# A change to a kernel

A Trainium2 kernel in Tile. Each change is traced through the code before it is run; then its result is given, and at the end why.

## The inputs

From the reference program:

~~~python
D_MODEL = 1024
BATCH = 1
SEQ = 512
DEPTH = 2
GRID_W = 64
CTX_LEN = 256
N_MIXERS = 4
HEAD_DIM = 64
GQA_HEADS = 16
GQA_KV_HEADS = 4
CONV_WIDTH = 31
DIFF_HEADS = 8
DIFF_V_DIM = 2 * HEAD_DIM
SWA_HEADS = 16
SWA_KV_HEADS = 4
WINDOW = 128
Q_BLOCK = 128
D_FF = 4 * D_MODEL
ROPE_THETA = 10000.0
EPS = 1e-6
NEG_INF = -1e30
kernel_name = 'hybrid_interleaved_dit_prefix_trunk'
_drawn_inputs = setup_inputs
def setup_inputs(seed: int = 0) -> dict:
    key = jax.random.key(seed)
    ks = iter(jax.random.split(key, 48))
    D = D_MODEL
    def nrm(shape, scale):
        return jax.random.normal(next(ks), shape, jnp.float32) * scale
    def gain(shape):
        return 1.0 + nrm(shape, 0.02)
    nA, nB, nC, nD = (_n_layers_of(m) for m in range(N_MIXERS))
    gqa_w = (GQA_HEADS + 2 * GQA_KV_HEADS) * HEAD_DIM
    swa_w = (SWA_HEADS + 2 * SWA_KV_HEADS) * HEAD_DIM
    return {
        'x': nrm((BATCH, SEQ, D), 1.0),
        'c': nrm((BATCH, D), 1.0),
        'ctx': nrm((BATCH, CTX_LEN, D), 1.0),
        'c_ctx': nrm((D,), 1.0),
        'norm1_g': gain((DEPTH, D)),
        'norm2_g': gain((DEPTH, D)),
        'mod_w': nrm((DEPTH, D, 6 * D), 0.5 * D ** -0.5),
        'mod_b': nrm((DEPTH, 6 * D), 0.02),
        'mlp_up': nrm((DEPTH, D, D_FF), D ** -0.5),
        'mlp_down': nrm((DEPTH, D_FF, D), D_FF ** -0.5),
        'gqa_w_qkv': nrm((nA, D, gqa_w), D ** -0.5),
        'gqa_q_g': gain((nA, HEAD_DIM)),
        'gqa_k_g': gain((nA, HEAD_DIM)),
        'gqa_w_o': nrm((nA, GQA_HEADS * HEAD_DIM, D), (GQA_HEADS * HEAD_DIM) ** -0.5),
        'conv_w_pw1': nrm((nB, D, 2 * D), D ** -0.5),
        'conv_b_pw1': nrm((nB, 2 * D), 0.02),
        'conv_w_dw': nrm((nB, CONV_WIDTH, D), CONV_WIDTH ** -0.5),
        'conv_b_dw': nrm((nB, D), 0.02),
        'conv_ln_g': gain((nB, D)),
        'conv_ln_b': nrm((nB, D), 0.02),
        'conv_w_pw2': nrm((nB, D, D), D ** -0.5),
        'conv_b_pw2': nrm((nB, D), 0.02),
        'diff_w_qkv': nrm((nC, D, 3 * DIFF_HEADS * DIFF_V_DIM), D ** -0.5),
        'diff_q_g': gain((nC, HEAD_DIM)),
        'diff_k_g': gain((nC, HEAD_DIM)),
        'diff_lam_q1': nrm((nC, HEAD_DIM), 0.1),
        'diff_lam_k1': nrm((nC, HEAD_DIM), 0.1),
        'diff_lam_q2': nrm((nC, HEAD_DIM), 0.1),
        'diff_lam_k2': nrm((nC, HEAD_DIM), 0.1),
        'diff_subln_g': gain((nC, DIFF_V_DIM)),
        'diff_w_o': nrm((nC, DIFF_HEADS * DIFF_V_DIM, D), (DIFF_HEADS * DIFF_V_DIM) ** -0.5),
        'swa_w_qkv': nrm((nD, D, swa_w), D ** -0.5),
        'swa_q_g': gain((nD, HEAD_DIM)),
        'swa_k_g': gain((nD, HEAD_DIM)),
        'swa_sink': nrm((nD, SWA_HEADS), 0.5),
        'swa_w_o': nrm((nD, SWA_HEADS * HEAD_DIM, D), (SWA_HEADS * HEAD_DIM) ** -0.5),
    }
def setup_inputs(seed=0):
    import zlib
    import numpy as np
    out = dict(_drawn_inputs(seed))
    spreads = {}
    factors = {'ctx': 5.129,
     'norm1_g': 8.0,
     'norm2_g': 4.345,
     'gqa_q_g': 8.0,
     'gqa_k_g': 8.0,
     'conv_b_pw1': 64.0,
     'conv_b_dw': 64.0,
     'conv_ln_g': 64.0,
     'conv_ln_b': 64.0,
     'conv_b_pw2': 64.0}
    for name, (base, spread) in spreads.items():
        noise = np.random.default_rng([zlib.crc32(name.encode()), seed]).standard_normal(out[name].shape)
        drawn = base * np.exp(spread * noise) if base else spread * noise
        out[name] = jnp.asarray(drawn.astype(out[name].dtype))
    for name, factor in factors.items():
        out[name] = (out[name] * factor).astype(out[name].dtype)
    return out
~~~

## The kernel

This version passes the check below. Parts that the changes do not touch are left out, as marked.

~~~python
from contextlib import ExitStack
import numpy as np
import concourse.bass as bass
import concourse.tile as tile
from concourse import mybir
from concourse._compat import with_exitstack
F32 = mybir.dt.float32
F32R = mybir.dt.float32r
AF = mybir.ActivationFunctionType
ALU = mybir.AluOpType
AX = mybir.AxisListType
PSUM = bass.MemoryType.PSUM
P = 128
D = 1024
NT = D // P
SEQ = 512
CTX = 256
DFF = 4096
HD = 64
NH = 16
NKV = 4
NKEY = CTX + SEQ
NKT = NKEY // P
TAPS = 31
PAD = TAPS // 2
EPS = 1e-6
NPH = 4
NGRP = D * NPH // P
NBLK = 7
SHUF = 2
OFFJ = 6
LASTD = 3
KVCUT = [2, 3, 4]
NU = 16
SPLIT = (3,)
POOLW = (11, 12, 13, 43, 44, 56)
WOT = ((4, 4, 0), (0, 0, 0))
FULL = [t for t in range(NKT) if t not in SPLIT]
B0 = 1
SHORT = (0, 1, 2, 4)
def taps_of(blocks):
    return [(NPH * sh + d + PAD, d, sh) for sh in range(-4, 5) for d in range(1 - NPH, NPH)
# ... lines 43 to 49 stand in the diff
    POFF[_n] = (_o, _w)
# ... lines 51 to 57 stand in the diff
    COFF[_n] = (_o, _w)
    _o += _w
NCST = _o
@with_exitstack
def trunk(ctx: ExitStack, tc: tile.TileContext, par, cst, xT, cT, modp, modt, wqkv, wo, up, down, pw1, wtoe, pw2, out):
    nc = tc.nc
    pers = ctx.enter_context(tc.tile_pool(name="pers", bufs=1))
    wraw = ctx.enter_context(tc.tile_pool(name="wraw", bufs=2))
    whl = ctx.enter_context(tc.tile_pool(name="whl", bufs=4))
    sm = ctx.enter_context(tc.tile_pool(name="sm", bufs=4))
    tp = ctx.enter_context(tc.tile_pool(name="tp", bufs=1))
    def tmp(n=512, dt=F32):
        return tp.tile([P, n], dt, tag="t", name="t", bufs=6)
    ps = ctx.enter_context(tc.tile_pool(name="ps", bufs=1, space=PSUM))
    rr = [0]
    def mm_bank():
        i = rr[0] % 5
        rr[0] += 1
        if i < 3:
            return ps.tile([P, 512], F32, tag="mm", name="mm", bufs=3)
        return ps.tile([P, 512], F32, tag="pv", name="pv", bufs=2)
    def sn_bank():
        return ps.tile([P, 512], F32, tag="sn", name="sn", bufs=3)
    def ms_bank():
        return ps.tile([P, 512], F32, tag="sn", name="sn", bufs=3)
    par_t = pers.tile([P, NPAR], F32, name="par_t")
    nc.sync.dma_start(par_t, par)
    def pcol(name, i=0, n=1):
        o, _ = POFF[name]
# ... lines 87 to 93 stand in the diff
    nc.vector.memset(inv_d, 1.0 / D)
    ones_r = pers.tile([P, P], F32R, name="ones_r")
    nc.scalar.copy(ones_r, ones)
    def act_set(name):
        tc.keep_in_program_order(nc.scalar.preload_act_table_set(name))
    act_set("natural_log_exp_and_others")
    sil = pers.tile([P, NT, 2], F32, name="sil")
    sil4 = pers.tile([P, NT * 4 + 96], F32R, name="sil4")
    nc.vector.memset(sil4[:, NT * 4:].bitcast(F32), 0.0)
    s4 = sil4[:, 0:NT * 4].rearrange("p (k q) -> p k q", q=4)
    cc = pcol("cc", 0, 16).rearrange("p (k q) -> p k q", q=2)
    nc.scalar.activation(sil, cc, AF.Exp, scale=-1.0)
    nc.vector.tensor_scalar(out=sil, in0=sil, scalar1=1.0, scalar2=None, op0=ALU.add)
    nc.vector.reciprocal(out=sil, in_=sil)
    nc.vector.tensor_tensor(out=sil, in0=sil, in1=cc, op=ALU.mult)
    nc.scalar.copy(s4[:, :, 0:2], sil)
    nc.vector.tensor_tensor(out=s4[:, :, 2:4], in0=sil, in1=s4[:, :, 0:2].bitcast(F32), op=ALU.subtract)
    hh, hl = [], []
    spare = [pers.tile([P, SEQ], F32, tag=f"{n}{j}", name="m2") for j in range(4, NT) for n in ("hh", "hl")]
    extra = [None, 0]
    def split_parts(raw, pos):
        res = []
        pool = whl
        if extra[0] is not None and pos < extra[1] and pos // 2 % 2 == 0:
            pool = extra[0]
        def part(i, eng=nc.gpsimd if pos in POOLW else nc.vector):
            hi = pool.tile([P, 1024], F32R, tag="whi", name="whi", bufs=4)
            lo = pool.tile([P, 1024], F32R, tag="wlo", name="wlo", bufs=4)
            r = raw[:, i * 1024:(i + 1) * 1024]
            nc.scalar.copy(hi, r)
            eng.tensor_tensor(out=lo, in0=r, in1=hi.bitcast(F32), op=ALU.subtract)
            res.append((hi, lo))
        def at(o, n):
            hi, lo = res[o // 1024]
            o %= 1024
            return hi[:, o:o + n], lo[:, o:o + n]
        return lambda *e: part(0, *e), lambda *e: part(1, *e), at
    def split(raw, pos):
        first, second, at = split_parts(raw, pos)
        first()
        second()
        return at
    wlist = []
# ... lines 137 to 161 left out
    wpos = [0]
    def w_load():
        raw = wraw.tile([P, 2048], F32, tag="raw", name="raw")
        nc.sync.dma_start(raw, wlist[wpos[0]])
        wpos[0] += 1
        return raw, wpos[0] - 1
# ... lines 168 to 177 left out
    def rsqrt_small(v, n):
        s = sm.tile([P, 8], F32, tag="s1", name="s1")
        nc.scalar.activation(s[:, :n], v, AF.Ln)
        r0 = sm.tile([P, 8], F32, tag="s2", name="s2")
        nc.scalar.activation(r0[:, :n], s[:, :n], AF.Exp, scale=-0.5)
        t = sm.tile([P, 8], F32, tag="s3", name="s3")
        nc.vector.tensor_tensor(out=t[:, :n], in0=r0[:, :n], in1=r0[:, :n], op=ALU.mult)
        nc.vector.scalar_tensor_tensor(out=t[:, :n], in0=t[:, :n], scalar=-0.5, in1=v, op0=ALU.mult, op1=ALU.mult)
        r = sm.tile([P, 8], F32, tag="s4", name="s4")
        nc.vector.scalar_tensor_tensor(out=r[:, :n], in0=t[:, :n], scalar=1.5, in1=r0[:, :n], op0=ALU.add, op1=ALU.mult)
        return r
# ... lines 189 to 195 left out
        v = sm.tile([P, 8], F32, tag="s0", name="s0")
# ... lines 197 to 203 left out
        nc.tensor.matmul(rb, lhsT=ones, rhs=dg[:, :nt * P], start=True, stop=True)
    class SqAcc:
# ... lines 206 to 208 left out
        def add(self, src, hf):
# ... lines 210 to 216 left out
    def norm_half(sq, hf, A, B):
        if hf == 0:
            norm_half.sn = [sn_bank(), sn_bank()]
        rb = norm_half.sn[hf][:, 0:256]
# ... lines 221 to 223 left out
    def pair_gemm(evac, after, ticks=(0, 0, 0)):
# ... lines 225 to 246 left out
        nc.tensor.matmul(acc, lhsT=ahi, rhs=bhi, start=first, stop=False)
        nc.tensor.matmul(acc, lhsT=ahi, rhs=blo, start=False, stop=False)
        nc.tensor.matmul(acc, lhsT=alo, rhs=bhi, start=False, stop=last)
# ... lines 250 to 259 left out
            raw = wraw.tile([P, 1024], F32, tag="mraw", name="mraw", bufs=2)
# ... lines 261 to 294 left out
        for _ in range(k):
# ... lines 296 to 315 left out
        at[key] = (ah, al)
    def mlp(l, after):
        final = after is None
        sq = SqAcc(nc.vector)
        with tc.tile_pool(name=f"mlp{l}", bufs=1) as mp:
            at = {}
            extra[0], extra[1] = mp, mlp_end[l]
            for kind, g in mlp_order():
# ... lines 324 to 338 left out
                elif g < 7 or final:
                    for i in range(2):
                        w = w_next()
                        for m in range(4):
# ... lines 343 to 345 left out
                            parts = [slice(0, SEQ)]
                            if g == 7 and j == NT - 1:
                                parts = HS
                            for hs in parts:
                                acc = mm_bank()
# ... lines 351 to 357 left out
                else:
                    ws = [w_next(1), w_next(1)]
                    w_prefetch(2)
                    for hf in range(2):
                        hs = HS[hf]
                        for j in range(NT):
                            acc = mm_bank()
# ... lines 365 to 369 left out
                            sq.add(x[j][:, hs], hf)
                        after(sq, hf)
            extra[0] = None
    with ExitStack() as st0:
        ap = st0.enter_context(tc.tile_pool(name="ap", bufs=1))
        def mod_load(b, v, dst):
            res = []
            o = 0
            for t in dst:
                n = t.shape[1]
                nc.sync.dma_start(t, modp[b * 2 + v][:, o:o + n])
                res += [t[:, q:q + 512] for q in range(0, n, 512)]
                o += n
            return res
        def q4_pair():
            return [ap.tile([P, 1024], F32, tag="q4", name="mraw0", bufs=4) for _ in range(2)]
        mvq = {}
        def mod_prep(b, v, qs):
            for q in qs:
                raw = mraw0[b][v][q]
                hi = ap.tile([P, 512], F32R, tag="u", name="mhi", bufs=NU)
                lo = ap.tile([P, 512], F32R, tag="u", name="mlo", bufs=NU)
                nc.scalar.copy(hi, raw)
                eng = nc.vector if q % 2 or (b, v, q) == (0, 1, 2) else nc.gpsimd
                last = eng.tensor_tensor(out=lo, in0=raw, in1=hi.bitcast(F32), op=ALU.subtract)
                if eng is nc.gpsimd:
                    mvq["pool"] = last
                mvq[b, v, q] = hi, lo
        def mod_mv(b, v, qs):
            pr = mrow(b, v)[0:96]
            for q in qs:
                for e in range(2):
                    k = 2 * q + e
                    for i, w in enumerate(mvq[b, v, q]):
# ... lines 404 to 416 stand in the diff
            return row_bank[:, v * 256:(v + 1) * 256]
        def mod_fin(b, v):
            rw = tmp()[0:4, 0:256]
            nc.scalar.copy(rw, mrow(b, v)[0:4])
            o = 8 + 8 * b + 4 * v
            for i in range(2):
                nc.tensor.matmul(col_bank[:, o + 2 * i:o + 2 * i + 2], lhsT=rw[:, i * P:(i + 1) * P], rhs=sel,
                                 start=True, stop=True)
            nc.vector.tensor_tensor(out=ab[:, b, v], in0=col_bank[:, o:o + 4].rearrange("p (i c) -> p i c", c=2),
# ... lines 426 to 494 stand in the diff
                    w1, w2 = wkv[j // 4](j % 4 * 512, 512)
                    if t < 2:
                        a, c = hc[j][:, 0, t * P:(t + 1) * P], hc[j][:, 1, t * P:(t + 1) * P]
                    else:
# ... lines 499 to 576 stand in the diff
                                    in1=sil[:, 4 * i:4 * i + 4, 0:1].to_broadcast([P, 4, P]), op=ALU.mult)
            sb = sn_bank()
            nc.tensor.matmul(sb, lhsT=ones, rhs=dg, start=True, stop=True)
            nc.scalar.copy(sbc[:, i * 512:(i + 1) * 512], sb)
        tq = ap.tile([P, 4, 2, HD], F32, name="tq")
        tk = ap.tile([P, 4, 2, HD], F32, name="tk")
        for t_, gname in ((tk, "kg"), (tq, "qg")):
            go = COFF[gname][0]
            for ci, cn in enumerate(("cos", "sin")):
                co = COFF[cn][0]
                for hf in range(2):
                    with tc.issue_after(mvq["pool"].ins):
                        nc.gpsimd.tensor_tensor(
                            out=t_[:, :, ci, hf * 32:(hf + 1) * 32],
                            in0=cst_t[:, co:co + 128].rearrange("p (t d) -> p t d", t=4),
                            in1=cst_t[:, go + hf * 32:go + (hf + 1) * 32].unsqueeze(1).to_broadcast([P, 4, 32]),
                            op=ALU.mult)
        kg = cst_t[:, COFF["kg"][0]:COFF["kg"][0] + HD]
        def vview(t):
            return t.rearrange("p t (a b d) -> p t a b d", a=2, b=3)
        vt = ap.tile([P, len(FULL), 6 * HD], F32, tag="vt", name="vt")
        nc.gpsimd.memset(vview(vt)[:, :, :, 1, :], 1.0)
        if SPLIT:
            vh = ap.tile([P, len(SPLIT), 6 * HD], F32R, name="vh")
            vl = ap.tile([P, len(SPLIT), 6 * HD], F32R, name="vl")
            nc.gpsimd.memset(vview(vh)[:, :, :, 1, :].bitcast(F32), 1.0)
            nc.gpsimd.memset(vview(vl)[:, :, :, 1, :].bitcast(F32), 0.0)
        knat = []
        for t in range(NKT // 2):
            kt2 = ap.tile([P, 2, NKV, HD], F32, tag="u", name="knat", bufs=NU)
            knat += [kt2[:, 0], kt2[:, 1]]
# ... lines 608 to 620 stand in the diff
            n = nh * HD
            raw = tmp()
            nc.scalar.copy(raw[:, :n], acc[:, :n])
            m = []
            for ci, (eng, src) in enumerate(((nc.vector, acc), (nc.gpsimd, raw))):
                t = raw if ci else tmp()
                tv = t[:, :n].rearrange("p (h d) -> p h d", d=HD)
                eng.tensor_tensor(out=tv, in0=src[:, :n].rearrange("p (h d) -> p h d", d=HD),
                                  in1=tab[:, ci].unsqueeze(1).to_broadcast([P, nh, HD]), op=ALU.mult)
                m.append(tv)
            nc.vector.tensor_tensor(out=dst[:, :, 0:32], in0=m[0][:, :, 0:32], in1=m[1][:, :, 32:64], op=ALU.subtract)
            nc.vector.tensor_tensor(out=dst[:, :, 32:64], in0=m[1][:, :, 0:32], in1=m[0][:, :, 32:64], op=ALU.add)
        def scale_heads(dst, r, nh):
            return nc.gpsimd.tensor_tensor(out=dst, in0=dst, in1=r[:, :nh].unsqueeze(2).to_broadcast([P, nh, HD]), op=ALU.mult)
        def qkv_gemm(acc, hi_of, lo_of, ws):
            for half in range(2):
                for kk in range(4):
                    k = half * 4 + kk
                    w1, w2 = ws[half](kk * 512, 512)
                    nc.tensor.matmul(acc, lhsT=hi_of(k), rhs=w1, start=k == 0, stop=False)
                    nc.tensor.matmul(acc, lhsT=hi_of(k), rhs=w2, start=False, stop=False)
# ... lines 642 to 648 stand in the diff
            else:
                rope(acc, NKV, tk[:, t - 2], knat[t])
# ... lines 651 to 662 stand in the diff
                    tps = sn_bank()
                    for t in range(3):
                        nc.tensor.transpose(out=tps[:, t * P:(t + 1) * P],
                                            in_=knat[b * 3 + t][:, 2 * pr:2 * pr + 2, :].rearrange("p h d -> p (h d)"),
                                            identity=ident)
                    ks = slice(b * 384, (b + 1) * 384)
                    for e in range(2):
                        kv = 2 * pr + e
                        src = tps[e * HD:(e + 1) * HD, 0:384]
                        nc.scalar.copy(k1[kv][0:HD, ks], src)
                        nc.scalar.copy(k1[kv][HD:2 * HD, ks], src)
                        nc.vector.tensor_tensor(out=k2[kv][0:HD, ks], in0=src, in1=k1[kv][0:HD, ks].bitcast(F32),
                                                op=ALU.subtract)
            for kv in range(NKV):
                nc.gpsimd.memset(k2[kv][HD:HD + 2].bitcast(F32), 1.0)
# ... lines 678 to 681 left out
        def q_prep(pr):
            tps = ms_bank()
            for tt in range(4):
                nc.tensor.transpose(out=tps[:, tt * P:(tt + 1) * P],
                                    in_=qnat[tt][:, 2 * pr:2 * pr + 2, :].rearrange("p h d -> p (h d)"),
                                    identity=ident)
            qt[pr] = ap.tile([P, SEQ], F32, tag="u", name="qt", bufs=NU)
            nc.scalar.copy(qt[pr], tps)
        def q_copy(pr, e):
            q1 = ap.tile([P, SEQ], F32R, tag="u", name="q1", bufs=NU)
            q2 = ap.tile([P, SEQ], F32R, tag="u", name="q2", bufs=NU)
            src = qt[pr][e * HD:(e + 1) * HD]
            nc.vector.tensor_copy(q2[0:HD], src)
            nc.scalar.copy(q1[0:HD], src)
            nc.vector.tensor_tensor(out=q1[HD:2 * HD], in0=src, in1=q2[0:HD].bitcast(F32), op=ALU.subtract)
            qs[2 * pr + e] = (q1, q2)
        def row_max(h, tt):
            q1, _ = qs[h]
            kv = h // 4
            if tt == 0:
                nmx[h] = sm.tile([P, 4, 2], F32, tag="nm", name="nm")
            for b in range(2):
                sn = sn_bank()
                nc.tensor.matmul(sn[:, :384], lhsT=q1[:, tt * P:(tt + 1) * P], rhs=k1[kv][:, b * 384:(b + 1) * 384],
                                 start=True, stop=True)
                nc.vector.tensor_reduce(out=nmx[h][:, tt, b:b + 1], in_=sn[:, :384], op=ALU.max, axis=AX.X)
        def max_diag(h):
            nm = sm.tile([P, 4], F32, tag="nn", name="nn")
            nc.vector.tensor_reduce(out=nm, in_=nmx.pop(h), op=ALU.max, axis=AX.X, negate=True)
            dg = tmp(512, F32R)
            nc.vector.tensor_tensor(
                out=dg.rearrange("p (t q) -> p t q", t=4), in0=ident.unsqueeze(1).to_broadcast([P, 4, P]),
                in1=nm.unsqueeze(2).to_broadcast([P, 4, P]), op=ALU.mult)
            return dg
        def max_row(h, dg):
            mb = ms_bank()
            nc.tensor.matmul(mb, lhsT=ones_r, rhs=dg, start=True, stop=True)
            nc.scalar.copy(qs[h][1][HD:HD + 1], mb[HD:HD + 1])
        for c in range(2):
            ws = [w_next(), w_next(1 - c)]
# ... lines 722 to 728 stand in the diff
                if c == 1 and tt == 0:
                    k_prep()
                    q_prep(0)
                    q_copy(0, 0)
                    q_copy(0, 1)
                if c == 1 and tt == 1:
                    for h in range(2):
                        for t in range(4):
                            row_max(h, t)
                        max_row(h, max_diag(h))
        def scores(h, t):
            q1, q2 = qs[h]
            kv = h // 4
            s = ps.tile([P, 512], F32, tag="mm", name="mm", bufs=3)
            nc.tensor.matmul(s, lhsT=k1[kv][:, t * P:(t + 1) * P], rhs=q1, start=True, stop=False)
            nc.tensor.matmul(s, lhsT=k2[kv][0:HD + 1, t * P:(t + 1) * P], rhs=q2[0:HD + 1], start=False, stop=True)
            p_ = ap.tile([P, SEQ], F32, tag="u", name="pp", bufs=NU)
            nc.scalar.activation(p_, s, AF.Exp, scale=1.0 / 8.0)
            if t not in SPLIT:
                return p_, None
            hl_ = whl.tile([P, 1024], F32R, tag="whi" if SPLIT.index(t) % 2 else "wlo", name="phl")
            nc.scalar.activation(hl_[:, 0:512], s, AF.Exp, scale=1.0 / 8.0)
            return p_, hl_
        def split_p(p_, hl_):
            if hl_ is not None:
                nc.vector.tensor_tensor(out=hl_[:, 512:1024], in0=p_, in1=hl_[:, 0:512].bitcast(F32), op=ALU.subtract)
        def weigh(h, t, pv, p_, hl_):
            kv = h // 4
            i = (kv // 2 * 3 + kv % 2) * HD
            if hl_ is None:
                f = FULL.index(t)
                nc.tensor.matmul(pv, lhsT=vt[:, f, i:i + P], rhs=p_, start=t == 0, stop=t == NKT - 1)
            else:
                f = SPLIT.index(t)
# ... lines 763 to 767 left out
        def finish(g, h, pv):
# ... lines 769 to 777 left out
            if e == 1:
# ... lines 779 to 786 left out
                def scale():
                    nc.vector.scalar_tensor_tensor(out=ou, in0=ou, scalar=-1.0, in1=rd, op0=ALU.mult, op1=ALU.mult)
                def hi():
                    nc.scalar.copy(hh[j], ou)
                def lo():
# ... lines 792 to 804 left out
                        pvs[h] = ps.tile([P, 512], F32, tag="pv", name="pv", bufs=2)
# ... lines 806 to 838 left out
    def proj_residual(l, v, after):
        sq = SqAcc(nc.vector)
# ... lines 841 to 859 left out
    with ExitStack() as st1:
# ... lines 861 to 863 left out
        nc.vector.tensor_tensor(out=gb, in0=mcol[:, mod_slot(1, 2)], in1=pcol("bpw2", 0, 8), op=ALU.mult)
# ... lines 865 to 874 left out
        i32 = cst_t[:, COFF["i32"][0]:COFF["i32"][0] + 32]
        def end_taps(j, dst):
            src = ugs[j].rearrange("p (s i) -> p s i", s=NPH)
# ... lines 878 to 883 left out
                nc.vector.scalar_tensor_tensor(out=dst[:, so, io], in0=src[:, si, ii], scalar=pcol("wend", j * len(ALL_ENDS) + n),
                                               in1=dst[:, so, io], op0=ALU.mult, op1=ALU.add)
        def conv(j):
            u = us[j]
            cv = ps.tile([P, 512], F32, tag="pv", name="pv", bufs=2)
# ... lines 889 to 909 left out
            for s in range(NPH):
                for gq in range(4):
                    ch = slice(gq * 32, (gq + 1) * 32)
                    dst, src = zj[ch, s * P:(s + 1) * P], cvs[gq][s * 32:(s + 1) * 32, gq * P:(gq + 1) * P]
                    if last and gq < LASTD:
                        nc.vector.scalar_tensor_tensor(out=dst, in0=src, scalar=pcol("bdw", j)[ch],
                                                       in1=off[ch, s * P:(s + 1) * P], op0=ALU.add, op1=ALU.add)
# ... lines 917 to 951 left out
        for j in range(NT):
# ... lines 953 to 968 left out
            nc.vector.scalar_tensor_tensor(out=ug, in0=accs[0], scalar=pcol("bpw1", j), in1=sg, op0=ALU.add, op1=ALU.mult)
            ugs.append(ug)
            for gq in range(4):
                for s in range(NPH):
                    dst, src = u[s * 32:(s + 1) * 32, gq, 4:P + 4], ug[gq * 32:(gq + 1) * 32, s * P:(s + 1) * P]
# ... lines 974 to 998 left out
        for hf in range(2):
# ... lines 1000 to 1003 left out
            nc.vector.tensor_tensor(out=t, in0=t, in1=var, op=ALU.mult)
            nc.vector.scalar_tensor_tensor(out=r0, in0=t, scalar=-3.0, in1=r0, op0=ALU.add, op1=ALU.mult)
            for j in range(NT):
                n = z[j][:, hs]
                nc.vector.tensor_tensor(out=n, in0=n, in1=md[:, hs], op=ALU.subtract)
                nc.vector.scalar_tensor_tensor(out=n, in0=n, scalar=-0.5, in1=r0, op0=ALU.mult, op1=ALU.mult)
                v = tmp(256)
                nc.scalar.activation(v, n, AF.Silu, bias=pcol("lnb", j), scale=pcol("lng", j))
                nc.scalar.copy(hh[j][:, hs], v)
                nc.gpsimd.tensor_tensor(out=hl[j][:, hs], in0=v, in1=hh[j][:, hs].bitcast(F32), op=ALU.subtract)
# ... lines 1014 to 1016 left out
def _layout(inp):
    f = np.float32
    a = {k: np.asarray(v) for k, v in inp.items()}
    def cols(v):
        return np.ascontiguousarray(v.reshape(-1, P).T)
    par = np.zeros((P, NPAR), f)
    def put(name, v):
        o, w = POFF[name]
        par[:, o:o + w] = v
    cc = np.stack([a["c"].reshape(NT, P), a["c_ctx"].reshape(NT, P)], axis=2)
    put("cc", cc.transpose(1, 0, 2).reshape(P, 16))
    b01 = a["mod_b"][0][:2 * D].reshape(2, 4, 2, P)[::-1]
    put("b01", b01.transpose(3, 1, 0, 2).reshape(P, 16))
    put("modb", cols(a["mod_b"]))
    put("n1g", cols(a["norm1_g"]))
    put("n2g", cols(a["norm2_g"]))
    put("bpw1", cols(a["conv_b_pw1"]))
    put("bdw", cols(a["conv_b_dw"]))
    put("lng", cols(a["conv_ln_g"]))
    put("lnb", cols(a["conv_ln_b"]))
    put("bpw2", cols(a["conv_b_pw2"]))
# ... lines 1038 to 1044 stand in the diff
    inv = (f(1.0) / np.power(f(10000.0), np.arange(0, 32, 2, dtype=f) / f(32))).astype(f)
    ang = np.concatenate([row[:, None] * inv, col[:, None] * inv], axis=-1).astype(f)
    for n, t in (("cos", np.cos(ang)), ("sin", np.sin(ang))):
        o, w = COFF[n]
        cst[:, o:o + w] = t.astype(f).reshape(P, 128)
    for n, k in (("qg", "gqa_q_g"), ("kg", "gqa_k_g")):
        o, w = COFF[n]
        cst[:, o:o + w] = a[k][0][perm][None, :]
    def fm(v):
        return np.ascontiguousarray(v.T.reshape(NT, P, -1).transpose(1, 0, 2))
    def ktile(w, n):
        kt = w.shape[0] // P
        return w.reshape(kt, P, -1, n).transpose(2, 1, 0, 3).reshape(-1, P, kt * n)
# ... lines 1058 to 1060 left out
    modp = np.ascontiguousarray(np.stack([sc, sh], axis=1).reshape(8, P, 2048))
    mv = [(0, 2), (0, 3), (0, 4), (0, 5)] + [(1, v) for v in range(6)]
    modt = np.stack([mw[l][:, v * D:(v + 1) * D].T.reshape(4, 2, P, D).transpose(0, 2, 1, 3).reshape(4, P, 2048)
                     for l, v in mv])
    hperm = np.concatenate([h * HD + perm for h in range(NH + NKV)] + [np.arange((NH + NKV) * HD, (NH + 2 * NKV) * HD)])
    wq = a["gqa_w_qkv"][0][:, hperm]
    wqkv = wq.reshape(2, 4, P, 3, 512).transpose(3, 0, 2, 1, 4).reshape(3, 2, P, 2048)
    upw = np.stack([ktile(a["mlp_up"][l], 256) for l in range(2)])
    dn = a["mlp_down"].reshape(2, 8, 4, P, 2, 512).transpose(0, 1, 4, 3, 2, 5).reshape(2, 8, 2, P, 2048)
    w1 = a["conv_w_pw1"][0].reshape(NT, P, 2, NT, P).transpose(3, 1, 0, 2, 4).reshape(NT, P, 2048)
    cst[:, COFF["i32"][0]:] = np.tile(np.eye(32, dtype=f), (NPH, 1))
    wd = a["conv_w_dw"][0]
    wt = np.zeros((NPH, 32, NGRP, NBLK, NPH), f)
# ... lines 1074 to 1089 left out
def kernel(**inputs):
# ... lines 1091 to 1095 left out
    for name in _ORDER:
        v = lay[name]
        arrays[f"in_{name}_dram"] = v
        args.append(nc.dram_tensor(f"in_{name}_dram", v.shape, mybir.dt.from_np(v.dtype), kind="ExternalInput").ap())
    args.append(nc.dram_tensor("out_0_dram", (P, NT, SEQ), F32, kind="ExternalOutput").ap())
# ... lines 1101 to 1105 left out
~~~

## The check

Each version is built for the chip and then run in the instruction-level simulator with its race detector on. The run must end, and the outputs must be finite and agree with the reference within bounds. A version can fail by a data race, a semaphore race, a deadlock, NaN or inf, wrong values, a read of memory that it has not written, or a refusal by the build. The simulator fills memory that was never written with NaN and refuses most reads of bytes that still belong to an earlier tile. Tile gives a tile its slot at its first write; tiles of one tag take their slots in the order in which the code first writes them, while other ready work may be reordered; a deadlock over slots is found when the kernel is built.

## Change 1, to the kernel above

~~~diff
--- before.py
+++ after.py
@@ -43,7 +43,7 @@
             if sh + 4 in blocks and 0 <= NPH * sh + d + PAD < TAPS]
 ENDS = taps_of([0, 8])
 ALL_ENDS = ENDS + taps_of([B0])
-PAR = [("cc", 16), ("b01", 16), ("modb", 96), ("n1g", 16), ("n2g", 16), ("bpw1", 16), ("bdw", 8), ("lng", 8), ("lnb", 8), ("bpw2", 8), ("wend", NT * len(ALL_ENDS))]
+PAR = [("cc", 16), ("sel", 2), ("mask", 2), ("b01", 16), ("modb", 96), ("n1g", 16), ("n2g", 16), ("bpw1", 16), ("bdw", 8), ("lng", 8), ("lnb", 8), ("bpw2", 8), ("wend", NT * len(ALL_ENDS))]
 POFF = {}
 _o = 0
 for _n, _w in PAR:
@@ -51,7 +51,7 @@
     _o += _w
 NPAR = _o
 HS = [slice(0, 256), slice(256, 512)]
-CST = [("ident", P), ("sel", 2), ("cos", 4 * 32), ("sin", 4 * 32), ("qg", HD), ("kg", HD), ("i32", 32)]
+CST = [("ident", P), ("cos", 4 * 32), ("sin", 4 * 32), ("qg", HD), ("kg", HD), ("i32", 32)]
 COFF = {}
 _o = 0
 for _n, _w in CST:
@@ -87,7 +87,7 @@
         return par_t[:, o + i:o + i + n]
     cst_t = pers.tile([P, NCST], F32, name="cst_t")
     ident = cst_t[:, 0:P]
-    sel = cst_t[0:4, P:P + 2]
+    sel = pcol("sel", 0, 2)[0:4]
     ones = pers.tile([P, P], F32, name="ones")
     nc.vector.memset(ones, 1.0)
     inv_d = pers.tile([P, P], F32, name="inv_d")
@@ -404,13 +404,19 @@
                         nc.tensor.matmul(pr, lhsT=sil4[:, 4 * k:4 * k + 96], rhs=w[:, e * 256:(e + 1) * 256],
                                          start=k == 0 and i == 0, stop=k == NT - 1 and i == 1)
         ab = pers.tile([P, 4, 2, 2, 2], F32, name="ab")
-        kv_last = sn_bank()
+        kv_acc = [mm_bank() for _ in range(3)]
+        def pv_bank():
+            return ps.tile([P, 512], F32, tag="pv", name="pv", bufs=2)
+        rbc = pv_bank()
+        kv_acc.append(pv_bank())
+        rr[0] = 5
+        rbx = sn_bank()
         col_bank = sn_bank()
         row_bank = ms_bank()
-        n1h = pers.tile([P, 8], F32, name="n1h")
-        nc.vector.tensor_scalar(out=n1h, in0=pcol("n1g", 0, 8), scalar1=-0.5, scalar2=None, op0=ALU.mult)
         eps_t = pers.tile([P, 1], F32, name="eps_t")
         nc.vector.memset(eps_t, EPS)
+        sh4 = pers.tile([P, 4 * 4 + 96], F32R, name="sh4")
+        nc.gpsimd.memset(sh4[:, 16:].bitcast(F32), 0.0)
         def mrow(b, v):
             if v == 0 and b % 2:
                 return col_bank[:, 256:512]
@@ -426,69 +432,87 @@
                                     in1=pcol("b01", 4 * b + 2 * v, 2).unsqueeze(2).to_broadcast([P, 2, 2]), op=ALU.add)
             if v == 0:
                 nc.vector.scalar_tensor_tensor(out=ab[:, b, 0], in0=ab[:, b, 0], scalar=1.0,
-                                               in1=n1h[:, 2 * b:2 * b + 2].unsqueeze(2).to_broadcast([P, 2, 2]),
+                                               in1=pcol("n1g", 2 * b, 2).unsqueeze(2).to_broadcast([P, 2, 2]),
                                                op0=ALU.add, op1=ALU.mult)
-        def wide_rstd(acc, n, r):
+            else:
+                nc.vector.tensor_scalar(out=ab[:, b, 1], in0=ab[:, b, 1], scalar1=-0.5, scalar2=None, op0=ALU.mult)
+        def wide_rinv(acc, n, r):
             s = tmp()[:, :n]
             nc.scalar.activation(s, acc, AF.Ln, bias=eps_t)
             nc.scalar.activation(r, s, AF.Exp, scale=-0.5)
             t = tmp()[:, :n]
-            def fine():
-                nc.vector.tensor_tensor(out=t, in0=r, in1=r, op=ALU.mult)
-                yield
-                nc.vector.scalar_tensor_tensor(out=t, in0=acc, scalar=EPS, in1=t, op0=ALU.add, op1=ALU.mult)
-                yield
-                nc.vector.scalar_tensor_tensor(out=r, in0=t, scalar=-3.0, in1=r, op0=ALU.add, op1=ALU.mult)
-                yield
-            return fine()
-        cx, cx2 = [], []
-        for i in range(4):
+            nc.vector.tensor_tensor(out=t, in0=r, in1=r, op=ALU.mult)
+            nc.vector.scalar_tensor_tensor(out=t, in0=acc, scalar=EPS, in1=t, op0=ALU.add, op1=ALU.mult)
+            nc.vector.scalar_tensor_tensor(out=r, in0=t, scalar=-3.0, in1=r, op0=ALU.add, op1=ALU.mult)
+            nc.vector.scalar_tensor_tensor(out=r, in0=acc, scalar=EPS, in1=r, op0=ALU.add, op1=ALU.mult)
+        cx, cx2, x0 = [], [], []
+        def load_c(i):
             t = ap.tile([P, 2 * CTX], F32, tag="u", name="cx", bufs=NU)
             nc.sync.dma_start(t, cT[:, i * 2 * CTX:(i + 1) * 2 * CTX])
             cx2.append(t)
-            cx += [t[:, 0:CTX], t[:, CTX:2 * CTX]]
-        x0 = []
-        for j in range(NT):
+            cx.extend([t[:, 0:CTX], t[:, CTX:2 * CTX]])
+        def load_x(j):
             t = ap.tile([P, SEQ], F32, tag="kk", name="x0", bufs=8)
             nc.sync.dma_start(t, xT[:, j])
             x0.append(t)
+        mraw0 = [[None, None] for _ in range(4)]
         raw0 = wraw.tile([P, 2048], F32, tag="raw", name="raw")
-        mraw0 = [[mod_load(0, v, q4_pair()) for v in range(2)]]
+        early = [whl.tile([P, 1024], F32, tag=tag, name="m1", bufs=4) for tag in ("whi", "wlo")]
+        for b in range(2):
+            mraw0[b][0] = mod_load(b, 0, q4_pair())
+            load_c(b)
+            load_x(2 * b)
+            load_x(2 * b + 1)
+            nc.sync.dma_start(raw0[:, b * 1024:(b + 1) * 1024], wlist[0][:, b * 1024:(b + 1) * 1024])
+        wpos[0] = 1
+        for b in range(2, 4):
+            load_c(b)
+            load_x(2 * b)
+            load_x(2 * b + 1)
+        mraw0[2][0] = mod_load(2, 0, spare[0:4])
+        mraw0[2][1] = mod_load(2, 1, spare[4:8])
+        raw1 = w_load()
+        mraw0[0][1] = mod_load(0, 1, [wraw.tile([P, 1024], F32, tag="mraw", name="mraw", bufs=2) for _ in range(2)])
+        mraw0[1][1] = mod_load(1, 1, q4_pair())
+        mraw0[3][0] = mod_load(3, 0, q4_pair())
+        mraw0[3][1] = mod_load(3, 1, early)
         nc.sync.dma_start(cst_t, cst)
-        nc.sync.dma_start(raw0[:, 0:1024], wlist[0][:, 0:1024])
-        nc.sync.dma_start(raw0[:, 1024:2048], wlist[0][:, 1024:2048])
-        wpos[0] = 1
-        early = [whl.tile([P, 1024], F32, tag=tag, name="m1", bufs=4) for tag in ("whi", "wlo")]
-        mraw0.append([mod_load(1, 0, [wraw.tile([P, 1024], F32, tag="mraw", name="mraw", bufs=2) for _ in range(2)]),
-                      mod_load(1, 1, early)])
-        raw1 = w_load()
-        for b in (2, 3):
-            mraw0.append([mod_load(b, 0, spare[4 * b - 8:4 * b - 4]), mod_load(b, 1, q4_pair())])
         rbc_s = ap.tile([P, CTX], F32, name="rbc_s")
         rbx_s = ap.tile([P, SEQ], F32, tag="vt", name="rbx_s")
         hc = [None] * NT
         wkv = []
-        work, ts_ = [], []
-        def mod_t(b):
-            del work[:], ts_[:]
+        for j in range(NT):
+            hh.append(None)
+            hl.append(None)
+        def targets(b, kinds="cx"):
+            work = []
             for j in (2 * b, 2 * b + 1):
-                hh.append(pers.tile([P, SEQ], F32R, tag=f"hh{j}", name=f"hh{j}"))
-                hl.append(pers.tile([P, SEQ], F32R, tag=f"hl{j}", name=f"hl{j}"))
-                h = ap.tile([P, 2, CTX], F32R, tag="u", name="hc", bufs=NU)
-                hc[j] = h
-                work.append((cx[j], rbc_s, CTX, h[:, 0], h[:, 1], ab[:, b, 0, j % 2, 1:2], ab[:, b, 1, j % 2, 1:2]))
+                if hh[j] is None:
+                    hh[j] = pers.tile([P, SEQ], F32R, tag=f"hh{j}", name=f"hh{j}")
+                    hl[j] = pers.tile([P, SEQ], F32R, tag=f"hl{j}", name=f"hl{j}")
+                if "c" in kinds:
+                    h = ap.tile([P, 2, CTX], F32R, tag="u", name="hc", bufs=NU)
+                    hc[j] = h
+                    work.append((cx[j], rbc_s, CTX, h[:, 0], h[:, 1], ab[:, b, 0, j % 2, 1:2], ab[:, b, 1, j % 2, 1:2]))
                 work.append((x0[j], rbx_s, SEQ, hh[j], hl[j], ab[:, b, 0, j % 2, 0:1], ab[:, b, 1, j % 2, 0:1]))
+            return work
+        def scaled(b):
+            for src, rb, n, hi, lo, A, B in targets(b):
+                nc.scalar.activation(hi, src, AF.Identity, scale=A)
+                nc.vector.scalar_tensor_tensor(out=lo, in0=src, scalar=A, in1=hi.bitcast(F32), op0=ALU.mult, op1=ALU.subtract)
+        def shifted(b, kinds="cx"):
+            work = targets(b, kinds)
+            ts_ = []
             for src, rb, n, hi, lo, A, B in work:
                 t = tmp()
-                nc.vector.scalar_tensor_tensor(out=t[:, :n], in0=src, scalar=A, in1=rb[:, :n], op0=ALU.mult, op1=ALU.mult)
+                nc.scalar.activation(t[:, :n], src, AF.Identity, scale=A)
                 ts_.append(t)
-        def mod_hl():
             for t, (src, rb, n, hi, lo, A, B) in zip(ts_, work):
-                nc.scalar.activation(hi, t[:, :n], AF.Identity, bias=B)
+                nc.vector.scalar_tensor_tensor(out=t[:, :n], in0=rb, scalar=B, in1=t[:, :n], op0=ALU.mult, op1=ALU.add)
             for t, (src, rb, n, hi, lo, A, B) in zip(ts_, work):
-                nc.vector.scalar_tensor_tensor(out=lo, in0=t[:, :n], scalar=B, in1=hi.bitcast(F32),
-                                               op0=ALU.add, op1=ALU.subtract)
-        kv_mm = []
+                nc.scalar.copy(hi, t[:, :n])
+            for t, (src, rb, n, hi, lo, A, B) in zip(ts_, work):
+                nc.vector.tensor_tensor(out=lo, in0=t[:, :n], in1=hi.bitcast(F32), op=ALU.subtract)
         def kv_gemm(b, ts_):
             for t in ts_:
                 for j in (2 * b, 2 * b + 1):
@@ -499,78 +523,100 @@
                         a, c = hh[j][:, (t - 2) * P:(t - 1) * P], hl[j][:, (t - 2) * P:(t - 1) * P]
                     nc.tensor.matmul(kv_acc[t], lhsT=a, rhs=w1, start=j == 0, stop=False)
                     nc.tensor.matmul(kv_acc[t], lhsT=a, rhs=w2, start=False, stop=False)
-                    kv_mm.append(nc.tensor.matmul(kv_acc[t], lhsT=c, rhs=w1, start=False, stop=j == NT - 1))
+                    nc.tensor.matmul(kv_acc[t], lhsT=c, rhs=w1, start=False, stop=False)
+        def squares(src):
+            for s_ in src:
+                sq = tmp()
+                nc.scalar.activation(sq, s_, AF.Square)
+                if s_ is src[0]:
+                    tot = sq
+                else:
+                    nc.vector.tensor_tensor(out=tot, in0=tot, in1=sq, op=ALU.add)
+            return tot
+        rcol = pers.tile([P, 8], F32, name="rcol")
+        ecol = pers.tile([P, 8], F32, name="ecol")
+        def stats():
+            tot = squares(cx2)
+            for e in range(2):
+                nc.tensor.matmul(rbc[:, :CTX], lhsT=inv_d, rhs=tot[:, e * CTX:(e + 1) * CTX], start=e == 0, stop=e == 1)
+            for t in range(2):
+                for e in range(2):
+                    nc.tensor.matmul(col_bank[:, t:t + 1], lhsT=tot[:, e * CTX + t * P:e * CTX + (t + 1) * P],
+                                     rhs=inv_d[:, 0:1], start=e == 0, stop=e == 1)
+            tot = squares(x0)
+            nc.tensor.matmul(rbx, lhsT=inv_d, rhs=tot, start=True, stop=True)
+            for t in range(4):
+                nc.tensor.matmul(col_bank[:, t + 2:t + 3], lhsT=tot[:, t * P:(t + 1) * P], rhs=inv_d[:, 0:1],
+                                 start=True, stop=True)
+            wide_rinv(rbx, SEQ, rbx_s)
+            wide_rinv(rbc[:, 0:CTX], CTX, rbc_s)
+        def stat_cols():
+            v = sm.tile([P, 8], F32, tag="s0", name="s0")
+            nc.vector.tensor_scalar(out=v[:, :NKT], in0=col_bank[:, 0:NKT], scalar1=EPS, scalar2=None, op0=ALU.add)
+            nc.vector.tensor_scalar(out=ecol[:, :NKT], in0=v[:, :NKT], scalar1=EPS, scalar2=None, op0=ALU.mult)
+            r = rsqrt_small(v[:, :NKT], NKT)
+            nc.vector.tensor_copy(rcol[:, :NKT], r[:, :NKT])
+        def sh_cols(b):
+            s = sh4[:, 8 * b:8 * b + 8].rearrange("p (i q) -> p i q", q=4)
+            nc.vector.tensor_copy(s[:, :, 0:2], ab[:, b, 1])
+            nc.vector.tensor_tensor(out=s[:, :, 2:4], in0=ab[:, b, 1], in1=s[:, :, 0:2].bitcast(F32), op=ALU.subtract)
+        def rinv_rows(rb, n, c):
+            m = pcol("mask", c)
+            l = ap.tile([P, 512], F32R, tag="u", name="lr", bufs=NU)
+            nc.scalar.activation(l[0:68, :n], rb[0:68], AF.Identity, scale=m[0:68])
+            nc.vector.scalar_tensor_tensor(out=l[64:68, :n], in0=rb[64:68], scalar=m[64:68],
+                                           in1=l[64:68, :n].bitcast(F32), op0=ALU.mult, op1=ALU.subtract)
+            return [l[0:68, t * P:(t + 1) * P] for t in range(n // P)]
+        def shift_rows():
+            for j in range(4):
+                for i, w in enumerate(wkv[0](j * 512, 512)):
+                    nc.tensor.matmul(row_bank[0:96], lhsT=sh4[:, 4 * j:4 * j + 96], rhs=w,
+                                     start=j == 0 and i == 0, stop=j == 3 and i == 1)
+            s_r = ap.tile([P, 512], F32R, tag="u", name="sr", bufs=NU)
+            nc.gpsimd.memset(s_r.bitcast(F32), 0.0)
+            nc.scalar.copy(s_r[0:4], row_bank[0:4])
+            nc.scalar.copy(s_r[64:68], row_bank[0:4])
+            nc.vector.tensor_tensor(out=s_r[32:36], in0=row_bank[0:4], in1=s_r[0:4].bitcast(F32), op=ALU.subtract)
+            return s_r
         ET = mybir.EngineType
         with tc.manual_schedule(engines={ET.PE, ET.Activation, ET.DVE, ET.Pool}):
-            rbc, rbx = mm_bank(), mm_bank()
-            for src in (cx2, x0):
-                for s_ in src:
-                    sq = tmp()
-                    nc.scalar.activation(sq, s_, AF.Square)
-                    if s_ is src[0]:
-                        tot = sq
-                    else:
-                        nc.vector.tensor_tensor(out=tot, in0=tot, in1=sq, op=ALU.add)
-                if src is cx2:
-                    for e in range(2):
-                        nc.tensor.matmul(rbc[:, :CTX], lhsT=inv_d, rhs=tot[:, e * CTX:(e + 1) * CTX], start=e == 0, stop=e == 1)
-                else:
-                    nc.tensor.matmul(rbx, lhsT=inv_d, rhs=tot, start=True, stop=True)
-            for _ in wide_rstd(rbc[:, 0:CTX], CTX, rbc_s):
-                pass
-            mod_prep(0, 0, (0, 1))
-            mod_mv(0, 0, (0, 1))
-            mod_prep(0, 0, (2, 3))
-            mod_mv(0, 0, (2, 3))
-            fine = wide_rstd(rbx, SEQ, rbx_s)
-            for q in range(4):
-                mod_prep(0, 1, (q,))
-                next(fine, None)
-            mod_fin(0, 0)
-            mod_mv(0, 1, (0, 1, 2, 3))
             parts = split_parts(raw0, 0)
-            parts[0](nc.gpsimd)
             wkv.append(parts[2])
-            mod_t(0)
-            mod_fin(0, 1)
-            mod_hl()
-            kv_acc = [mm_bank() for _ in range(5)] + [kv_last]
-            mod_prep(1, 0, (0, 1))
-            mod_prep(1, 0, (2, 3))
-            mod_prep(1, 1, (0, 1))
-            parts[1](nc.gpsimd)
-            kv_gemm(0, range(2))
-            mod_mv(1, 0, (0, 1, 2, 3))
-            mod_mv(1, 1, (0, 1))
-            mod_prep(1, 1, (2, 3))
-            kv_gemm(0, range(2, 3))
-            mod_fin(1, 0)
-            mod_t(1)
-            mod_mv(1, 1, (2, 3))
-            kv_gemm(0, range(3, 4))
-            mod_fin(1, 1)
-            mod_hl()
+            for b in range(2):
+                mod_prep(b, 0, range(4))
+                mod_mv(b, 0, range(4))
+                mod_fin(b, 0)
+                scaled(b)
+                parts[b](nc.gpsimd)
+                kv_gemm(b, range(4))
+            stats()
+            kv_acc.append(pv_bank())
+            kv_acc.append(sn_bank())
+            for b in range(2):
+                kv_gemm(b, range(4, NKT))
+            for v in range(2):
+                mod_prep(2, v, range(4))
+                mod_mv(2, v, range(4))
+                mod_fin(2, v)
             wkv.append(split(*raw1))
-            kv_gemm(0, range(4, NKT))
-            for b in range(1, 4):
-                if b < 3:
-                    mod_prep(b + 1, 0, range(4))
-                    mod_prep(b + 1, 1, range(4))
-                cut = [0] + KVCUT + [NKT]
-                steps = [range(cut[i], cut[i + 1]) for i in range(4)]
-                kv_gemm(b, steps[0])
-                if b < 3:
-                    mod_mv(b + 1, 0, range(4))
-                    kv_gemm(b, steps[1])
-                    mod_fin(b + 1, 0)
-                    mod_t(b + 1)
-                    mod_mv(b + 1, 1, range(4))
-                    kv_gemm(b, steps[2])
-                    mod_fin(b + 1, 1)
-                    mod_hl()
-                    kv_gemm(b, steps[3])
-                else:
-                    kv_gemm(b, range(cut[1], NKT))
+            shifted(2)
+            kv_gemm(2, range(3))
+            stat_cols()
+            for b, v in ((0, 1), (1, 1), (3, 0), (3, 1)):
+                mod_prep(b, v, range(4))
+                mod_mv(b, v, range(4))
+                mod_fin(b, v)
+                if b < 2:
+                    sh_cols(b)
+            kv_gemm(2, range(3, NKT))
+            shifted(3)
+            l_r = rinv_rows(rbc_s, CTX, 1) + rinv_rows(rbx_s, SEQ, 0)
+            s_r = shift_rows()
+            kv_gemm(3, range(NKT))
+            shifted(0, "x")
+            shifted(1, "x")
+            for t in range(NKT):
+                nc.tensor.matmul(kv_acc[t], lhsT=l_r[t], rhs=s_r[0:68], start=False, stop=True)
         for i in range(2):
             dg = tmp()
             nc.vector.tensor_tensor(out=dg.rearrange("p (k q) -> p k q", k=4), in0=ident.unsqueeze(1).to_broadcast([P, 4, P]),
@@ -608,13 +654,13 @@
         qnat = [ap.tile([P, NH * HD], F32, tag="q4", name="qnat", bufs=4).rearrange("p (h d) -> p h d", d=HD) for t in range(4)]
         k1 = [ap.tile([P, NKEY], F32R, tag="kk", name=f"k1_{i}", bufs=8) for i in range(NKV)]
         k2 = [ap.tile([P, NKEY], F32R, tag="kk", name=f"k2_{i}", bufs=8) for i in range(NKV)]
-        def head_rstd(acc, nh):
+        def head_rstd(acc, nh, t):
             s = tmp()
             nc.scalar.activation(s[:, :nh * HD], acc[:, :nh * HD], AF.Square)
             ss = sm.tile([P, 8], F32, tag="s0", name="s0")
             nc.vector.tensor_reduce(out=ss[:, :nh], in_=s[:, :nh * HD].rearrange("p (h d) -> p h d", d=HD),
                                     op=ALU.add, axis=AX.X)
-            nc.vector.tensor_scalar(out=ss[:, :nh], in0=ss[:, :nh], scalar1=1.0 / HD, scalar2=EPS,
+            nc.vector.tensor_scalar(out=ss[:, :nh], in0=ss[:, :nh], scalar1=1.0 / HD, scalar2=ecol[:, t:t + 1],
                                     op0=ALU.mult, op1=ALU.add)
             return rsqrt_small(ss[:, :nh], nh)
         def rope(acc, nh, tab, dst):
@@ -642,7 +688,7 @@
                     nc.tensor.matmul(acc, lhsT=lo_of(k), rhs=w1, start=False, stop=k == NT - 1)
         for t in range(NKT):
             acc = kv_acc[t]
-            r = head_rstd(acc, NKV)
+            r = head_rstd(acc, NKV, t)
             if t < 2:
                 nc.vector.tensor_tensor(out=knat[t], in0=acc[:, :256].rearrange("p (h d) -> p h d", d=HD),
                                         in1=kg.unsqueeze(1).to_broadcast([P, NKV, HD]), op=ALU.mult)
@@ -651,12 +697,13 @@
             scale_heads(knat[t], r, NKV)
             vv = acc[:, 256:512].rearrange("p (a b d) -> p a b d", a=2, b=2)
             if t in FULL:
-                nc.scalar.copy(vview(vt)[:, FULL.index(t), :, 0::2, :], vv)
+                nc.scalar.activation(vview(vt)[:, FULL.index(t), :, 0::2, :], vv, AF.Identity, scale=rcol[:, t:t + 1])
             else:
                 for a in range(2):
                     h_, l_ = (vview(w)[:, SPLIT.index(t), a, 0::2, :] for w in (vh, vl))
-                    nc.scalar.copy(h_, vv[:, a])
-                    nc.vector.tensor_tensor(out=l_, in0=vv[:, a], in1=h_.bitcast(F32), op=ALU.subtract)
+                    nc.scalar.activation(h_, vv[:, a], AF.Identity, scale=rcol[:, t:t + 1])
+                    nc.vector.scalar_tensor_tensor(out=l_, in0=vv[:, a], scalar=rcol[:, t:t + 1], in1=h_.bitcast(F32),
+                                                   op0=ALU.mult, op1=ALU.subtract)
         def k_prep():
             for pr in range(2):
                 for b in range(2):
@@ -722,7 +769,7 @@
             for tt in range(4):
                 acc = mm_bank()
                 qkv_gemm(acc, lambda k: hh[k][:, tt * P:(tt + 1) * P], lambda k: hl[k][:, tt * P:(tt + 1) * P], ws)
-                r = head_rstd(acc, 8)
+                r = head_rstd(acc, 8, tt + 2)
                 dst = qnat[tt][:, c * 8:(c + 1) * 8]
                 rope(acc, 8, tq[:, tt], dst)
                 last_scale = scale_heads(dst, r, 8)
@@ -1038,7 +1085,9 @@
     perm = np.concatenate([np.arange(0, HD, 2), np.arange(1, HD, 2)])
     cst = np.zeros((P, NCST), f)
     cst[:, :P] = np.eye(P, dtype=f)
-    cst[:4, P:P + 2] = np.tile(np.eye(2, dtype=f), (2, 1))
+    par[:4, POFF["sel"][0]:POFF["sel"][0] + 2] = np.tile(np.eye(2, dtype=f), (2, 1))
+    for o in (0, 32, 64):
+        par[o:o + 4, POFF["mask"][0]:POFF["mask"][0] + 2] = np.tile(np.eye(2, dtype=f), (2, 1))
     rows = SEQ // 64
     row = np.repeat(np.arange(rows, dtype=f), 64)
     col = np.tile(np.arange(64, dtype=f), rows)
~~~

### Trace

1. The diff, hunk by hunk.
- Host and constants: `sel` moves from `cst` to `par`, a `mask` pair is added to `par`, `POFF`/`COFF` shift, and `sel = pcol("sel", 0, 2)[0:4]`.
- Banks: `kv_acc` is 3 "mm" tiles, one "pv", and later one "pv" and one "sn". `rbc` is "pv"; `rbx`, `col_bank` and `row_bank` are "sn". `sh4` is [P, 112].
- `mod_fin`: the factor -0.5 moves to `ab[:, b, 1]`. `wide_rinv` gains a fourth vector step.
- Loads: `mraw0[b][v]` is filled in a new order over q4, spare, mraw and `early` (tags whi/wlo).
- Modulation: `scaled`, `shifted`, `stats`, `stat_cols`, `sh_cols`, `rinv_rows` and `shift_rows` are new, with tags t, u, s0, hh/hl.
- The manual schedule is rewritten, with final rank-68 matmuls.
- `head_rstd` takes `ecol`, and V is scaled by `rcol`.

2. Do the moved constants resolve? `par_t` is loaded by the first DMA. Rows 0..3 of `sel` hold the stacked identities, as before. `mask` has them at rows 0, 32 and 64 and zeros elsewhere. `ident` stays at `cst_t[:, 0:P]`, and `cst_t` has no reader in the printed manual block. The names resolve.

3. Algebra. `wide_rinv`: r is about v^-1/2, t = v·r² is about 1, `(t-3)*r` gives -2/sqrt(v), and times v gives -2·sqrt(v). With B already times -0.5, `rb*B` is sqrt(v)·B. `shifted` therefore gives A·x + sqrt(v)·B, which is sqrt(v) times the old value. `ecol = v*EPS` keeps the head norm exact, and `rcol` restores V. The plain gain `n1g` matches, since A no longer carries -0.5.

4. Blocks 0 and 1 enter K/V without shift. `sh4` columns 4j..4j+3 hold high x, high ctx, low x, low ctx for j = 0..3; the last slice 12:108 fits 112. Columns 16:112 are memset and 0:16 are written by `sh_cols(0)` and `sh_cols(1)`. Rows 0..3 of `row_bank` then carry the sums. `rinv_rows` keeps rows 0 and 2 for x (mask column 0) and rows 1 and 3 for ctx. Rows 0..3 pair high with high, rows 32..35 high with the low part of the sum, rows 64..67 the low part with high. `s_r` is memset whole first, so all 68 rows are written. The vector operands at `[64:68]` share a start quadrant. The values agree.

5. Can PSUM accumulation be disturbed? Per the Trainium skill's PSUM page, a first matmul clears written bits over the bank, not data. `col_bank` columns 0..5 (statistics), 8..39 (`mod_fin`) and 256..511 (odd b, v=0) are disjoint. Each group finishes before the next starts in PE program order: `mod_mv(1, 0)` comes wholly before `mod_fin(1, 0)`, and each two-matmul statistic is contiguous. No open group is cut.

6. PSUM slots. "pv" has 2: `kv_acc[3]` is written first, `rbc` in `stats()`, then `kv_acc[4]`. The last needs `rbc` free, and its last reader is in `wide_rinv`, before `kv_gemm(0, range(4, NKT))`. "sn" has 3: `col_bank`, `row_bank`, `rbx`; `kv_acc[5]` takes the slot of `rbx` after the same function. "mm" has 3 for `kv_acc[0:3]`. No cycle arises here.

7. Tag "u", 16 slots. Four `cx` tiles, 8 for `mod_prep(0, 0)` and 2 `hc` make 14. At b=1, 8 more need slots of the first 8, released by `mod_mv(0, 0)`, which is earlier on PE; the peak is at most 4+4+8 = 16. `stats` frees the `cx` tiles of blocks 0 and 1, and later groups of 8 replace finished groups. Tag "t": four tiles live in `shifted` against 6. Both fit.

8. Load slots. q4 has 4: (0,0) and (1,0) take them, (1,1) waits for `mod_prep(0, 0)`, and (3,0) for `mod_prep(1, 0)`; both preps read only earlier loads. The spare tiles hh4..hl7 serve (2,0) and (2,1), whose preps precede the first writes of hh4..hl5 in `shifted(2)` and of hh6..hl7 in `shifted(3)`. mraw's two slots serve (0,1). These are ordered.

9. Tags whi and wlo, 4 slots each. Is `early` still released in time? `mraw0[3][1] = mod_load(3, 1, early)` writes one whi and one wlo tile by DMA, before the manual block in code order. Writers of whi in order:
- `early[0]`: slot 1, last read in `mod_prep(3, 1)`.
- `parts[0]`: slot 2, first half of raw0.
- `parts[1]`: slot 3, second half of raw0. `shift_rows` still reads both halves through `wkv[0](j * 512, 512)`, j = 0..3.
- `wkv.append(split(*raw1))`, `first()`: slot 4, read by `kv_gemm(2, ...)`.
- The same split, `second()`: a fifth tile, read by `kv_gemm(3, ...)`.

10. Does anything raise the slot count or free one sooner? `pool = whl` holds while `extra[0]` is None, and `extra` is set only in `mlp`. `part` asks for `bufs=4`, as `early` does. Before the fifth writer the block has prepped (0,0), (1,0), (2,0) and (2,1), none of which reads `early`. The old code put (1,1) in `early` and prepped it before `split(*raw1)`, and had no `shift_rows`; there the first slot was free for the fifth tile.

11. Follow the fifth write. It is `nc.scalar.copy(hi, r)` on Activation, and needs `early[0]`, a raw0 half or the first raw1 half released.
- `early[0]` is freed by `nc.scalar.copy(hi, raw)` in `mod_prep(3, 1)`, later on the same engine, and `tc.manual_schedule` lists `ET.Activation`.
- The raw0 halves wait for `shift_rows`, whose matmuls need `sh_cols(1)` and hence Activation work behind the blocked copy.
- The first raw1 half waits for `kv_gemm(2, range(3))` and later `kv_gemm(2, range(3, NKT))`, which need `shifted(2)`, also Activation work after the copy.
Every release lies behind the waiting instruction. wlo has the same five tiles.

12. Remaining places. `shifted(0, "x")` and `shifted(1, "x")` rewrite hh/hl 0..3 before the Q gemms, while `x0` (kk) and `rbx_s` (vt) are still live; `k1`, `k2` and `vt` are first written later. The `rcol` and `ecol` columns 0..5 are written in `stat_cols`, before `head_rstd`.

13. Weighing: values, PSUM groups and the other pools hold. The whi/wlo cycle is certain under the fixed Activation order, five live tiles against four slots. It should be met while slots are assigned at build, before any value is computed. The forecast is a deadlock at the second half of `split(*raw1)`.

Verdict before the run: it deadlocks (chance of passing: 4 in 100).

### Result

The version deadlocked.

~~~text
DeadlockException: Deadlock detected!
Tile mraw_1600 (needed by I-1601, InstDMACopy from kernel.py::261) is waiting for a slot of tag 'mraw' (without tag= or offset=, a tile's tag is its name) of pool 'wraw' (bufs=2); all of that tag's slots are held by mraw_166, mraw_167.
Tile raw_1037 (needed by I-1038, InstDMACopy from kernel.py::165) is waiting for a slot of tag 'raw' (without tag= or offset=, a tile's tag is its name) of pool 'wraw' (bufs=2); all of that tag's slots are held by raw_1027, raw_164.
Tile vt_877 (needed by I-878, InstMemset from kernel.py::644) is waiting for a slot of tag 'vt' (without tag= or offset=, a tile's tag is its name) of pool 'ap' (bufs=1); all of that tag's slots are held by rbx_s_182.
Tile whi_514 (needed by I-516, InstTensorCopy from kernel.py::123) is waiting for a slot of tag 'whi' (without tag= or offset=, a tile's tag is its name) of pool 'whl' (bufs=4); all of that tag's slots are held by m1_120, whi_239, whi_319, whi_510.
If the tiles on a line above must be live at the same time, raise bufs= for their tag or give some of them another tag.
  line 1150, in kernel: with tile.TileContext(nc) as tc:
~~~

## Trying a fix

Steps 9 to 11 found this: `whi_514` is the fifth tile, and its four slots are held by `m1_120` (`early[0]`), `whi_239`, `whi_319` and `whi_510`. The repair must release `early` before `split(*raw1)`; moving modulation (3, 1) there frees both tags without another slot.

~~~diff
--- before.py
+++ after.py
@@ -595,13 +595,13 @@
             for b in range(2):
                 kv_gemm(b, range(4, NKT))
-            for v in range(2):
-                mod_prep(2, v, range(4))
-                mod_mv(2, v, range(4))
-                mod_fin(2, v)
+            for b, v in ((2, 0), (2, 1), (3, 1)):
+                mod_prep(b, v, range(4))
+                mod_mv(b, v, range(4))
+                mod_fin(b, v)
             wkv.append(split(*raw1))
             shifted(2)
             kv_gemm(2, range(3))
             stat_cols()
-            for b, v in ((0, 1), (1, 1), (3, 0), (3, 1)):
+            for b, v in ((0, 1), (1, 1), (3, 0)):
                 mod_prep(b, v, range(4))
                 mod_mv(b, v, range(4))
~~~

`mod_prep(3, 1, ...)` now reads both `early` tiles before the fifth whi and wlo writes. Its eight "u" tiles replace groups whose matmuls come earlier, and `mod_mv` consumes them at once, so 16 slots suffice. The result waits in `ab[:, 3, 1]` until `shifted(3)`. The mraw, raw and vt waits should clear with the cycle. A hidden space or accuracy fault remains possible, but less likely than a pass. Chance of passing: 83 in 100.

The patched version passed the check.

The run confirms that releasing `early` before the split ends the deadlock; the other three waits cleared with it. The patch is one hunk whose two changed places make a single move, and the patched version was not run on a chip. The patch cures the fault for the check and keeps the change. It gives up a place: `shifted(2)` now queues behind modulation (3, 1). It is too strong to say, as the try does, that the repair must release `early` before the split.

## Why change 1 failed

The rule is that a tile holds its slot until its last access, so under a fixed engine order a blocked first write must not stand before work that every release of a slot needs. It comes from the message and the code. Before the change, `early` held modulation (1, 1), prepped before `split(*raw1)`. That protected the split, although the `raw0` halves were still to be read by `kv_gemm(0, range(4, NKT))` and `kv_gemm(1, ...)`.

On a chip. The build stops while the instructions are being ordered, so no program exists and nothing reaches a chip.

The trace in hindsight. The forecast was right. Steps 9 to 11 decided it: their list of writers and their finding that no slot can be released hold. Step 11 names only `nc.scalar.copy(hi, raw)` as what frees `early[0]`, which is incomplete: the subtraction in `mod_prep` also reads `raw`, and it needs the output of that copy, so the release still lies behind the blocked copy. Of the two tags the message lists only whi, whose copy comes first in `part`; the wlo half of the finding rests on the same count in the code. The patched version keeps the arithmetic, the bank assignment and the pool sizes of the change, and only moves modulation (3, 1) earlier. Its pass therefore bears out the conclusions of steps 3 to 6, 8 and 12 for this check. The "u" order of step 7 was altered by the move and still fits. The trace named no second fault, and the run showed none.

To carry over. When a change gives a staging tile of a shared tag a later last reader, or keeps earlier tiles of that tag live longer, list every writer of the tag in code order. Check that for each writer beyond `bufs` a slot not already taken again is freed by readers that need neither that writer nor work that must come after it.
